# A change to a kernel

A Trainium2 kernel in Tile for eight cores. Each change is traced through the code before it is run; then its result is given, and at the end why.

## The inputs

From the reference program:

~~~python
D_MODEL = 1024
BATCH = 1
SEQ = 2048
DEPTH = 1
D_MIX = D_MODEL
D_MLSTM = D_MIX // 2
D_CONV = D_MIX - D_MLSTM
N_MLSTM_HEADS = 4
HEAD_DIM = D_MLSTM // N_MLSTM_HEADS
N_CONV_GROUPS = 4
CONV_GROUP_DIM = D_CONV // N_CONV_GROUPS
CONV_WIDTH = 31
QK_CONV_WIDTH = 4
CHUNK = 128
D_FF = 4 * D_MODEL
EPS = 1e-6
D_IN_PROJ = 4 * D_MLSTM + 2 * N_MLSTM_HEADS + 2 * D_CONV
kernel_name = "hybrid_mlstm_conformerconv_sqrelu_sandwich"
_drawn_inputs = setup_float32
def setup_float32(seed: int = 0) -> dict:
    key = jax.random.key(0)
    ks = jax.random.split(key, 20)
    f32 = jnp.float32
    def gain(k, shape):
        return (1.0 + 0.1 * jax.random.normal(k, shape)).astype(f32)
    def dense(k, shape, fan_in):
        return (jax.random.normal(k, shape) * fan_in ** -0.5).astype(f32)
    f_bias = jnp.linspace(3.0, 6.0, N_MLSTM_HEADS)[None, :] + 0.1 * jax.random.normal(ks[4], (DEPTH, N_MLSTM_HEADS))
    i_bias = 0.1 * jax.random.normal(ks[5], (DEPTH, N_MLSTM_HEADS))
    return {
        "x": jax.random.normal(ks[0], (BATCH, SEQ, D_MODEL), f32),
        "pre_mix_norm_w": gain(ks[1], (DEPTH, D_MODEL)),
        "w_in": dense(ks[2], (DEPTH, D_MODEL, D_IN_PROJ), D_MODEL),
        "qk_conv_w": dense(ks[3], (DEPTH, QK_CONV_WIDTH, 2 * D_MLSTM), QK_CONV_WIDTH),
        "qk_conv_b": (0.02 * jax.random.normal(ks[6], (DEPTH, 2 * D_MLSTM))).astype(f32),
        "gate_bias": jnp.concatenate([i_bias, f_bias], axis=-1).astype(f32),
        "mlstm_norm_w": gain(ks[7], (DEPTH, D_MLSTM)),
        "conv_w": dense(ks[8], (DEPTH, CONV_WIDTH, D_CONV), CONV_WIDTH),
        "conv_b": (0.02 * jax.random.normal(ks[9], (DEPTH, D_CONV))).astype(f32),
        "conv_norm_w": gain(ks[10], (DEPTH, D_CONV)),
        "conv_norm_b": (0.02 * jax.random.normal(ks[11], (DEPTH, D_CONV))).astype(f32),
        "w_out": dense(ks[12], (DEPTH, D_MIX, D_MODEL), D_MIX),
        "post_mix_norm_w": gain(ks[13], (DEPTH, D_MODEL)),
        "pre_mlp_norm_w": gain(ks[14], (DEPTH, D_MODEL)),
        "w_ff1": dense(ks[15], (DEPTH, D_MODEL, D_FF), D_MODEL),
        "w_ff2": dense(ks[16], (DEPTH, D_FF, D_MODEL), D_FF),
        "post_mlp_norm_w": gain(ks[17], (DEPTH, D_MODEL)),
    }
def setup_float32(seed=0):
    import zlib
    import numpy as np
    out = dict(_drawn_inputs(seed))
    spreads = {}
    factors = {'qk_conv_b': 4.72, 'conv_norm_b': 4.86}
    for name, (base, spread) in spreads.items():
        noise = np.random.default_rng([zlib.crc32(name.encode()), seed]).standard_normal(out[name].shape)
        drawn = base * np.exp(spread * noise) if base else spread * noise
        out[name] = __import__('jax').numpy.asarray(drawn.astype(out[name].dtype))
    for name, factor in factors.items():
        out[name] = (out[name] * factor).astype(out[name].dtype)
    return out
def setup_inputs():
    return {k: jnp.asarray(v).astype(jnp.bfloat16) for k, v in setup_float32(0).items()}
~~~

## The kernel

This version passes the check below. Parts that the changes do not touch are left out, as marked.

~~~python
import math
import numpy as np
import concourse.bass as bass
from concourse import mybir
from concourse.expressions import smax
from concourse.libnrt import PhysicalAddress
from concourse.replica_groups import get_dma_mask_from_physical, logical_to_physical_core_id
BF = mybir.dt.bfloat16
F32 = mybir.dt.float32
A = mybir.AluOpType
AF = mybir.ActivationFunctionType
ET = mybir.EngineType
EPS = 1e-6
GROUPS = [list(range(8))]
LNS = math.log(128.0 ** -0.5)
def input_shard_spec():
    return {}
def _bf16_table():
    t = np.zeros((128, 864), np.float32)
    t[:, 0:128] = np.eye(128)
    s = np.arange(128)
    t[:, 224:352] = np.where(s[:, None] > s[None, :], -1e30, 0.0)
    for h in range(4):
        for k in (h, 32 + h, 64 + h):
            t[k, 352 + 128 * h:352 + 128 * (h + 1)] = 1.0
    t[:, 128:192] = (s[:, None] % 64 == np.arange(64)[None, :])
    t[:, 192:224] = (s[:, None] % 32 == np.arange(32)[None, :])
    return t
def _rank_table():
    t = np.zeros((8, 128, 32), np.float32)
    for r in range(8):
        t[r, :, 0] = 1.0 if r > 0 else 0.0
        t[r, :, 8:16] = (np.arange(8) < r)[None, :]
        t[r, :, 16:24] = np.where(np.arange(8) < r, 0.0, -1e30)[None, :]
        t[r, :, 24:28] = (np.arange(128)[:, None] == np.arange(4)[None, :])
    return t.reshape(8 * 128, 32)
def kernel(tc, ins, outs):
    nc = tc.nc
    out = outs[0]
    V, S, P, T = nc.vector, nc.scalar, nc.gpsimd, nc.tensor
# ... lines 41 to 44 left out
    w_out = ins["w_out"][0].rearrange("(k p) e -> p k e", p=128)
# ... lines 46 to 54 left out
    ):
        sb = tc.alloc_tile_pool(name="act1", bufs=1)
        def mm(name, shape=(128, 512)):
            return pmm.tile(list(shape), F32, tag="mm", name=name)
        warm = cst.tile([128, 8], F32, name="warm")
        V.memset(warm[:], 0.0)
        S.activation(warm[:, 0:1], warm[:, 1:2], AF.Softplus)
        wz = wk.tile([128, 512], BF, tag="jk", bufs=2, name="wz")
        V.memset(wz[:], 0.0)
        cw = cst.tile([32, 512], BF, name="cw")
        V.memset(cw[:], 0.0)
        halfc = cst.tile([128, 8], F32, name="halfc")
        V.memset(halfc[:], -0.5)
        pid = nc.sync.partition_id()
        xt = [sb.tile([128, 1024], BF, name=f"x{j}") for j in range(2)]
        xh = sb.tile([32, 1024], BF, name="xh")
        for j in range(2):
            nc.sync.dma_start(out=xt[j][:], in_=x[0, bass.ds(pid * 256 + 128 * j, 128), :])
        nc.sync.dma_start(out=xh[:], in_=x[0, bass.ds(smax(pid * 256 - 32, 0), 32), :])
        rt = cst.tile([128, 32], F32, name="rt")
        nc.sync.dma_start(out=rt[:], in_=rt_d[bass.ds(pid * 128, 128), :])
        bi = cst.tile([128, 224], BF, name="bi")
        P.dma_start(out=bi[:], in_=bt_d[:, 0:224])
        ident, eye2, eye32 = bi[:, 0:128], bi[:, 128:192], bi[:, 192:224]
        def vec(nm):
            src = ins[nm][0]
            return src.rearrange("t (k p) -> (t k) p", p=128) if nm == "qk_conv_w" else src.rearrange("(k p) -> k p", p=128)
        vra = cst.tile([48, 128], BF, name="vra")
        vrb = cst.tile([24, 128], BF, name="vrb")
        for nm, o, n in (("pre_mix_norm_w", 0, 8), ("qk_conv_b", 8, 8), ("qk_conv_w", 16, 32)):
            P.dma_start(out=vra[o:o + n, :], in_=vec(nm))
        P.dma_start(out=cw[0:31, :], in_=ins["conv_w"][0])
        wg = cst.tile([128, 8, 8], BF, name="wg")
        nc.sync.dma_start(out=wg[:], in_=w_in[:, :, 2048:2056])
        def wload(src):
            t = wts.tile([128, 8, 512] if src.shape[1] == 8 else [128, 4, 1024], BF, tag="w", name="w")
            nc.sync.dma_start(out=t[:], in_=src)
            return t
        w_k = wload(w_in[:, :, 512:1024])
        gb = cst.tile([4, 2], BF, name="gb")
        nc.sync.dma_start(out=gb[:], in_=ins["gate_bias"][0].rearrange("(g h) -> h g", g=2))
        bt = cst.tile([128, 640], BF, name="bt")
        nc.sync.dma_start(out=bt[:], in_=bt_d[:, 224:864])
        maskneg = bt[:, 0:128]
        def sel(h):
            return bt[:, 128 + 128 * h:256 + 128 * h]
# ... lines 101 to 103 left out
        w_q = wload(w_in[:, :, 0:512])
# ... lines 105 to 107 left out
        def pw_half(out_, in_, n=1):
            P.tensor_tensor(out_, in_, halfc[0:in_.shape[0], 0:n], A.pow)
        pwm = mm("pwm")
        for _ in range(10):
            T.matmul(pwm[:], wz[:, 0:128], wz[:], start=True, stop=True)
        hA = sb.tile([128, 5, 290], BF, name="hA")
        hB = sb.tile([128, 3, 290], BF, name="hB")
        def hT(k, a, b):
            return hA[:, k, a:b] if k < 5 else hB[:, k - 5, a:b]
        vt = cst.tile([128, 48], F32, name="vt")
        vt2 = cst.tile([128, 24], F32, name="vt2")
# ... lines 119 to 123 left out
        def pn_sq(i):
            t, p, _ = xs[i]
            ss = wk.tile([128, 2], F32, tag="ss", bufs=3, name="ss")
            jk = wk.tile([128, 512], BF, tag="jk", bufs=2, name="jk")
            jk2 = wk.tile([128, 512], BF, tag="jk2", bufs=1, name="jk2")
            S.activation(jk[0:p, :], t[:, 0:512], AF.Square, scale=1.0 / 32, accum_out=ss[0:p, 0:1])
            V.scalar_tensor_tensor(jk2[0:p, :], t[:, 512:1024], 1.0 / 1024, t[:, 512:1024], A.mult, A.mult, accum_out=ss[0:p, 1:2])
            ms = wk.tile([128, 2], F32, tag="ms", bufs=3, name="ms")
# ... lines 132 to 136 left out
        def pn_x(i):
            t, p, _ = xs[i]
            xq = wk.tile([128, 1024], BF, tag="xn", name="xq")
            V.tensor_scalar(xq[0:p, :], t[:], msq[i][0:p, 1:2], None, A.mult)
            xqs.append(xq)
        def pn_t(i):
            _, p, _ = xs[i]
            tp = ptp.tile([128, 5, 128], BF, tag="tp", name="tp")
            tq = pmm.tile([128, 3, 128], BF, tag="mm", name="tq")
            for k in range(8):
                dst = tp[:, k, 0:p] if k < 5 else tq[:, k - 5, 0:p]
                T.transpose(dst, xqs[i][0:p, 128 * k:128 * (k + 1)], bi[0:p, 0:p])
            tps.append((tp, tq))
        def pn_e(i):
            _, p, off = xs[i]
            for k in range(5, 8):
                S.activation(hB[:, k - 5, off:off + p], tps[i][1][:, k - 5, 0:p], AF.Copy, scale=pmw[:, k:k + 1])
            V.tensor_tensor(hA[:, :, off:off + p], tps[i][0][:, :, 0:p], pmw[:, 0:5].unsqueeze(2).to_broadcast([128, 5, p]), A.mult)
        pn_sq(0)
        pn_sq(1)
        pv = ptp.tile([128, 1024], BF, tag="tp", name="pv")
# ... lines 158 to 162 left out
        for b in range(16):
            for s in range(4):
                T.matmul(pw[32 * s:32 * s + 32, b, :], cw[:, 32 * b:32 * b + 32], bi[0:32, 8 * s:8 * s + 8], start=True, stop=True, tile_position=(0, 32 * s))
        pn_x(1)
        pn_t(1)
        pn_sq(2)
        pn_e(0)
        pn_x(2)
        pn_e(1)
        pn_t(2)
        pn_e(2)
        w2c = cst.tile([128, 16, 8], BF, name="w2c")
        S.activation(w2c[:], pw[:], AF.Copy, scale=0.5)
        WD = cst.tile([128, 16, 8, 32], BF, name="WD")
        def wd(g):
            P.tensor_tensor(WD[:, 4 * g:4 * g + 4].rearrange("p a b c -> p (a b) c"), eye32.unsqueeze(1).to_broadcast([128, 32, 32]),
                            w2c[:, 4 * g:4 * g + 4].rearrange("p a b -> p (a b)").unsqueeze(2).to_broadcast([128, 32, 32]), A.mult)
        I4 = rt[0:4, 24:28]
        gbf = cst.tile([4, 2], F32, name="gbf")
        gbn = cst.tile([4, 1], F32, name="gbn")
        zer = sb.tile([4, 256], F32, name="zer")
        P.memset(zer[:], 0.0)
        P.tensor_copy(gbf[:], gb[:])
        P.tensor_scalar(gbn[:], gbf[:, 1:2], -1.0, None, A.mult)
        pay = sb.tile([128, 4, 130], BF, name="pay")
        P.memset(pay[:], 0.0)
        R = sb.tile([128, 256], BF, name="R")
        P.memset(R[:], 0.0)
        va = sb.tile([128, 2, 4, 130], BF, name="va")
        P.memset(va[:, :, :, 128:130], 1.0)
        u = sb.tile([128, 4, 290], BF, name="u")
        P.memset(u[:, :, 288:290], 0.0)
        US = sb.tile([128, 16, 266], BF, name="US")
        ones4 = cst.tile([4, 128], F32, name="ones4")
        P.memset(ones4[:], 1.0)
        lns = cst.tile([128, 1], F32, name="lns")
        P.memset(lns[:], LNS)
        def row(name, n=256):
            return sb.tile([4, n], F32, name=name)
        pgi, pgf = mm("pgi", (4, 256)), mm("pgf", (4, 256))
        for c in range(2):
            for (pg, c0) in ((pgf, 4), (pgi, 0)):
                for k in range(8):
                    T.matmul(pg[:, 128 * c:128 * c + 128], wg[:, k, c0:c0 + 4], hT(k, 32 + 128 * c, 160 + 128 * c), start=(k == 0), stop=(k == 7))
        sp, nb, aa, mm_ = (row(n) for n in ("sp", "nb", "aa", "mm_"))
        S.activation(sp[:], pgf[:], AF.Softplus, scale=-1.0, bias=gbn[:])
        V.tensor_tensor_scan(nb[:], sp[:], zer[:], 0.0, A.add, A.add)
        V.scalar_tensor_tensor(aa[:], pgi[:], gbf[:, 0:1], nb[:], A.add, A.add)
        V.tensor_tensor_scan(mm_[:], aa[:], aa[:], -1e30, A.max, A.max)
        sw, wrow = row("sw"), row("wrow")
        V.tensor_scalar(sw[:], aa[:], mm_[:, 255:256], None, A.subtract)
        S.activation(wrow[:], sw[:], AF.Exp)
        gpay = sb.tile([4, 2], F32, name="gpay")
        P.tensor_tensor(gpay[:, 0:1], mm_[:, 255:256], nb[:, 255:256], A.subtract)
        P.tensor_scalar(gpay[:, 1:2], nb[:, 255:256], -1.0, None, A.mult)
        gev = sb.tile([4, 8, 2], F32, name="gev")
        every = sb.tile([128, 8, 520], BF, name="every")
        r1, r2 = row("r1"), row("r2")
        hi, mi = sb.tile([4, 256], BF, name="hi"), sb.tile([4, 256], BF, name="mi")
        P.tensor_scalar(hi[:], mm_[:], -1.0, None, A.mult)
# ... lines 223 to 228 left out
        def qk_mm(w, h, ch, eng):
            ps = mm("pqk")
            for k in range(8):
                T.matmul(ps[:, 0:259], w[:, k, 128 * h:128 * (h + 1)], hT(k, 29, 288), start=(k == 0), stop=(k == 7))
            z = wk.tile([128, 256], F32, tag="z", bufs=6, name="z")
            S.activation(z[:], ps[:, 0:256], AF.Identity, scale=qcw[:, ch:ch + 1], bias=qcb[:, ch:ch + 1])
            for j in range(1, 4):
                eng.scalar_tensor_tensor(z[:], ps[:, j:j + 256], qcw[:, 8 * j + ch:8 * j + ch + 1], z[:], A.mult, A.add)
            return z
        kT = sb.tile([128, 4, 256], BF, name="kT")
        qT = sb.tile([128, 4, 256], BF, name="qT")
        zk = [qk_mm(w_k, h, 4 + h, V) for h in range(4)]
        wd(0)
        for c in range(2):
# ... lines 243 to 245 left out
            if c == 0:
                for h in range(2):
                    S.activation(kT[:, h, :], zk[h][:], AF.Silu)
            S.copy(va[:, c, :, 0:128], ps[:].rearrange("p (h e) -> p h e", h=4))
        for h in range(2, 4):
            S.activation(kT[:, h, :], zk[h][:], AF.Silu)
        pc = mm("pc")
        for c in range(2):
            T.matmul(pc[:, 8 * c:8 * c + 4], aa[:, 128 * c:128 * c + 128], I4, start=True, stop=True)
            T.matmul(pc[:, 8 * c + 4:8 * c + 8], wrow[:, 128 * c:128 * c + 128], I4, start=True, stop=True)
        pv2 = ptp.tile([128, 1024], BF, tag="tp", name="pv2")
        T.transpose(pv2[:, 0:24], vrb[:], bi[0:24, 0:24])
        acol = sb.tile([128, 2, 8], F32, name="acol")
        V.tensor_copy(acol[:].rearrange("p a b -> p (a b)"), pc[:, 0:16])
        S.copy(vt2[:], pv2[:, 0:24])
        zq = [qk_mm(w_q, h, h, V) for h in range(2)]
        kw = sb.tile([128, 2, 4, 128], BF, name="kw")
        for c in range(2):
            tp = ptp.tile([128, 8, 128], BF, tag="tp", name="tpk")
            for h in range(4):
                T.transpose(tp[:, h, :], kT[:, h, 128 * c:128 * c + 128], ident)
            V.tensor_tensor(kw[:, c, :, :], tp[:, 0:4, :], acol[:, c, 4:8].unsqueeze(2).to_broadcast([128, 4, 128]), A.mult)
        zq += [qk_mm(w_q, h, h, V) for h in range(2, 4)]
        for hp in range(2):
            ps = mm("pst")
            for h2 in range(2):
                h = 2 * hp + h2
                for c in range(2):
                    T.matmul(ps[:, 129 * h2:129 * h2 + 129], kw[:, c, h, :], va[:, c, h, 0:129], start=(c == 0), stop=(c == 1))
            S.copy(pay[:, 2 * hp:2 * hp + 2, 0:129], ps[:, 0:258].rearrange("p (h e) -> p h e", h=2))
        for h in range(4):
            S.activation(qT[:, h, :], zq[h][:], AF.Silu)
        with tc.collective(replica_groups=GROUPS, shared_outs=[gev[:], every[:]], sems=2) as cc:
            i0 = cc.remote_dma_broadcast_einops(gev[:], gpay[:], remote_sem=cc.sems[0], repeat="R p f -> S p R f")
# ... lines 280 to 285 left out
        def vg(g):
            pga, pva = mm("pga"), mm("pva")
            for (ps, w) in ((pga, w_ga), (pva, w_va)):
                for k in range(8):
                    T.matmul(ps[:, 0:288], w[:, k, 128 * g:128 * (g + 1)], hT(k, 0, 288), start=(k == 0), stop=(k == 7))
            th = wk.tile([128, 288], BF, tag="th", name="th")
            S.activation(th[:], pga[:, 0:288], AF.Tanh, scale=0.5)
            V.scalar_tensor_tensor(u[:, g, 0:288], th[:], 1.0, pva[:, 0:288], A.add, A.mult)
        def shift(g):
            for s in range(4):
                for b in range(4):
                    nc.sync.dma_start(out=US[32 * s:32 * s + 32, 4 * g + b:4 * g + b + 5:4, :], in_=u[32 * b:32 * b + 32, g:g + 2, 8 * s:8 * s + 266])
        for g in range(2):
            vg(g)
        shift(0)
        pre, wl, suml, msk = (sb.tile([4, 8], F32, name=n) for n in ("pre", "wl", "suml", "msk"))
        Bv, Mv = gev[:, :, 1], gev[:, :, 0]
        z8 = cst.tile([4, 8], F32, name="z8")
# ... lines 304 to 306 left out
        pr = sb.tile([4, 2], F32, name="pr")
        V.tensor_reduce(pr[:, 0:1], msk[:], mybir.AxisListType.X, A.add)
        V.tensor_tensor(wl[:], Mv, pre[:], A.subtract)
        V.scalar_tensor_tensor(wl[:], wl[:], pr[:, 0:1], rt[0:4, 16:24], A.add, A.add)
        V.tensor_reduce(pr[:, 1:2], wl[:], mybir.AxisListType.X, A.max)
        V.tensor_tensor(pr[:, 1:2], pr[:, 1:2], pr[:, 0:1], A.max)
        wexp = sb.tile([4, 8], F32, name="wexp")
        V.tensor_scalar(suml[:], wl[:], pr[:, 1:2], None, A.subtract)
        mt, al, be, em = (row(n) for n in ("mt", "al", "be", "em"))
        t1, t2, t3 = r1, r2, sw
        V.tensor_scalar(mt[:], mm_[:], pr[:, 1:2], None, A.max)
        V.tensor_tensor(t1[:], mm_[:], mt[:], A.subtract)
        V.tensor_scalar(t3[:], mt[:], pr[:, 1:2], None, A.subtract)
        V.tensor_tensor(t2[:], nb[:], mt[:], A.subtract)
        V.tensor_scalar(t2[:], t2[:], 80.0, None, A.min)
        for g in range(2, 4):
            vg(g)
        shift(2)
        gate_t = cst.tile([1, 8], BF, name="gate_t")
        nc.sync.dma_start(out=gate_t[:], in_=every[0:1, 7, 0:8])
        w_ou = [wload(w_out[:, :, 512 * i:512 * (i + 1)]) for i in range(2)]
        xr = cst.tile([128, 4, 512], BF, name="xr")
        wpost = cst.tile([128, 512], BF, name="wpost")
        wpost2 = cst.tile([128, 512], BF, name="wpost2")
        for h in range(2):
            nc.sync.dma_start(out=xr[64 * h:64 * h + 64, :, :], in_=x[0, bass.ds(pid * 256, 256), 512 * h:512 * h + 512].rearrange("(t p) f -> p t f", p=64))
            nc.sync.dma_start(out=wpost[64 * h:64 * h + 64, :], in_=ins["post_mix_norm_w"][0:1, 512 * h:512 * h + 512].to_broadcast([64, 512]))
            nc.sync.dma_start(out=wpost2[64 * h:64 * h + 64, :], in_=ins["post_mlp_norm_w"][0:1, 512 * h:512 * h + 512].to_broadcast([64, 512]))
        w_1 = [wload(w1v[:, :, 512 * i:512 * (i + 1)]) for i in range(8)]
        w_2 = [wload(w2v[:, 4 * i:4 * i + 4, :]) for i in range(8)]
        S.activation(wexp[:], suml[:], AF.Exp)
        S.activation(al[:], t1[:], AF.Exp, bias=lns[0:4, :])
        S.activation(be[:], t3[:], AF.Exp, scale=-1.0, bias=lns[0:4, :])
        S.activation(em[:], t2[:], AF.Exp)
        wdg = sb.tile([4, 8, 4], F32, name="wdg")
        V.tensor_tensor(wdg[:], wexp[:].unsqueeze(2).to_broadcast([4, 8, 4]), I4.unsqueeze(1).to_broadcast([4, 8, 4]), A.mult)
        EE = []
        for h in range(4):
            pe = mm("pe")
            T.matmul(pe[:, 0:256], sel(h), R[:, 0:256], start=True, stop=False)
            T.matmul(pe[:, 0:128], ident, maskneg, start=False, stop=True)
            T.matmul(pe[:, 256:384], sel(h), R[:, 128:256], start=True, stop=False)
            T.matmul(pe[:, 256:384], ident, maskneg, start=False, stop=True)
            E = sb.tile([128, 384], BF, name=f"E{h}")
            S.activation(E[:, 0:256], pe[:, 0:256], AF.Exp, bias=acol[:, 0, h:h + 1])
            S.activation(E[:, 256:384], pe[:, 256:384], AF.Exp, bias=acol[:, 1, h:h + 1])
            EE.append(E)
        pc2 = mm("pc2")
        T.matmul(pc2[:, 24:56], ones4[:], wdg[:].rearrange("p a b -> p (a b)"), start=True, stop=True)
        for c in range(2):
            for i, rr in enumerate((al, be, em)):
                T.matmul(pc2[:, 12 * c + 4 * i:12 * c + 4 * i + 4], rr[:, 128 * c:128 * c + 128], I4, start=True, stop=True)
        abe = sb.tile([128, 64], F32, name="abe")
        V.tensor_copy(abe[:, 0:56], pc2[:, 0:56])
        def abc(c, i, h=0, n=1):
            return abe[:, 12 * c + 4 * i + h:12 * c + 4 * i + h + n]
        for h in range(4):
            for r in range(7):
                o = i = every[:, r, 130 * h:130 * h + 130]
                wc = abe[:, 24 + 4 * r + h:25 + 4 * r + h]
                if h == 3 or (h == 1 and r % 2):
                    S.activation(o, i, AF.Copy, scale=wc)
                else:
                    V.tensor_scalar(o, i, wc, None, A.mult)
        EP = []
        for h in range(4):
            ps = mm("psc")
            T.matmul(ps[:, 0:256], kT[:, h, 0:128], qT[:, h, :], start=True, stop=True)
            T.matmul(ps[:, 256:384], kT[:, h, 128:256], qT[:, h, 128:256], start=True, stop=True)
            V.tensor_tensor(EE[h][:], ps[:, 0:384], EE[h][:], A.mult)
            EP.append(EE[h])
        tho = sb.tile([128, 2, 512], BF, name="tho")
        def ogate(c):
            ps = mm("po")
            for k in range(8):
                T.matmul(ps[:], hT(k, 32 + 128 * c, 160 + 128 * c), w_o[:, k, :], start=(k == 0), stop=(k == 7))
            S.activation(tho[:, c, :], ps[:], AF.Tanh, scale=0.5)
        cvb = sb.tile([128, 4, 256], BF, name="cvb")
        def dconv(g):
            ps = mm("pcv", (128, 256))
            for j in range(8):
                for b in range(4):
                    T.matmul(ps[32 * b:32 * b + 32, :], WD[:, 4 * g + b, j, :], US[:, 4 * g + b, 2 + j:258 + j], start=(j == 0), stop=(j == 7), tile_position=(0, 32 * b))
            S.activation(cvb[:, g, :], ps[:], AF.Identity, bias=cbv[:, g:g + 1])
        def cvtr(c):
            tp = ptp.tile([128, 4, 128], BF, tag="tp", name="tpv")
            for g in range(4):
                T.transpose(tp[:, g, :], cvb[:, g, 128 * c:128 * c + 128], ident)
            return tp
        yT = cst.tile([128, 8, 256], BF, name="yT")
        def conv_norm(c, ps):
            st = wk.tile([128, 4, 6], F32, tag="cst_", name="st")
            mv = wk.tile([128, 4, 2], F32, tag="cmv_", name="mv")
            for g in range(4):
                V.bn_stats(st[:, g, :], ps[:, g, :])
            for g in range(4):
                V.bn_aggr(mv[:, g, :], st[:, g, :])
            rs = wk.tile([128, 12], F32, tag="rs", name="rs")
            V.tensor_scalar(rs[:, 0:4], mv[:, :, 1], EPS, None, A.add)
            pw_half(rs[:, 4:8], rs[:, 0:4], 4)
            P.tensor_tensor(rs[:, 8:12], mv[:, :, 0], rs[:, 4:8], A.mult)
            P.tensor_scalar(rs[:, 8:12], rs[:, 8:12], -1.0, None, A.mult)
            zc = wk.tile([128, 512], BF, tag="zc", name="zc")
            for g in range(4):
                S.activation(zc[:, 128 * g:128 * g + 128], ps[:, g, :], AF.Identity, scale=rs[:, 4 + g:5 + g], bias=rs[:, 8 + g:9 + g])
            return zc
        def conv_out(c, zc):
            tp = ptp.tile([128, 8, 128], BF, tag="tp", name="tpc")
            for g in range(4):
                T.transpose(tp[:, g, :], zc[:, 128 * g:128 * g + 128], ident)
            for g in range(4):
                S.activation(yT[:, 4 + g, 128 * c:128 * c + 128], tp[:, g, :], AF.Silu, bias=cnb[:, g:g + 1], scale=cnw[:, g:g + 1])
        for g in range(4):
            dconv(g)
        ptv0 = cvtr(0)
        zc0 = conv_norm(0, ptv0)
        Cin = sb.tile([128, 4, 130], BF, name="Cin")
        for hp in range(2):
            pci = mm("pci")
            for r in range(7):
                T.matmul(pci[:, 0:260], ident, every[:, r, 260 * hp:260 * hp + 260], start=(r == 0), stop=(r == 6))
            V.tensor_copy(Cin[:, 2 * hp:2 * hp + 2, :].rearrange("p b e -> p (b e)"), pci[:, 0:260])
        num = sb.tile([128, 2, 4, 130], F32, name="num")
        for h in range(4):
            pin, pit = mm("pin", (128, 2, 130)), mm("pit", (128, 2, 130))
            T.matmul(pit[:, 0, 0:129], EP[h][:, 0:128], va[:, 0, h, 0:129], start=True, stop=True)
            T.matmul(pit[:, 1, 0:129], EP[h][:, 128:256], va[:, 0, h, 0:129], start=True, stop=False)
            T.matmul(pit[:, 1, 0:129], EP[h][:, 256:384], va[:, 1, h, 0:129], start=False, stop=True)
            for c in range(2):
                T.matmul(pin[:, c, 0:129], qT[:, h, 128 * c:128 * c + 128], Cin[:, h, 0:129], start=True, stop=True)
            for c in range(2):
                tmp = wk.tile([128, 130], F32, tag="tmp", bufs=4, name="tmp")
                S.activation(tmp[:, 0:129], pin[:, c, 0:129], AF.Copy, scale=abc(c, 1, h))
                V.scalar_tensor_tensor(num[:, c, h, 0:129], pit[:, c, 0:129], abc(c, 0, h), tmp[:, 0:129], A.mult, A.add)
        ogate(0)
        conv_out(0, zc0)
        ptv1 = cvtr(1)
        ogate(1)
        def head_stats(c):
            st = wk.tile([128, 4, 6], F32, tag="cst_", name="st2")
            mv = wk.tile([128, 4, 2], F32, tag="cmv_", name="mv2")
            for h in range(4):
                V.bn_stats(st[:, h, :], num[:, c, h, 0:128])
            dn = wk.tile([128, 4], F32, tag="dn", name="dn")
            V.scalar_tensor_tensor(dn[:], num[:, c, :, 128], -1.0, num[:, c, :, 128], A.mult, A.max)
            for h in range(4):
                V.bn_aggr(mv[:, h, :], st[:, h, :])
            V.tensor_tensor(dn[:], dn[:], abc(c, 2, 0, 4), A.max)
            V.reciprocal(dn[:], dn[:])
            v2 = wk.tile([128, 16], F32, tag="vr2", name="v2")
            V.tensor_tensor(v2[:, 0:4], dn[:], dn[:], A.mult)
            V.tensor_tensor(v2[:, 0:4], v2[:, 0:4], mv[:, :, 1], A.mult)
            V.tensor_scalar(v2[:, 0:4], v2[:, 0:4], EPS, None, A.add)
            pw_half(v2[:, 4:8], v2[:, 0:4], 4)
            P.tensor_tensor(v2[:, 8:12], v2[:, 4:8], dn[:], A.mult)
            P.tensor_tensor(v2[:, 12:16], mv[:, :, 0], v2[:, 8:12], A.mult)
            P.tensor_scalar(v2[:, 12:16], v2[:, 12:16], -1.0, None, A.mult)
            hn = wk.tile([128, 512], BF, tag="hn", name="hn")
            for h in range(4):
                S.activation(hn[:, 128 * h:128 * h + 128], num[:, c, h, 0:128], AF.Identity, scale=v2[:, 8 + h:9 + h], bias=v2[:, 12 + h:13 + h])
            return hn
        def head_gate(c, hn):
            ym = wk.tile([128, 512], BF, tag="ym", bufs=1, name="ym")
            V.scalar_tensor_tensor(ym[:], tho[:, c, :], 1.0, hn[:], A.add, A.mult)
            return ym
        def head_out(c, ym):
            tp = ptp.tile([128, 8, 128], BF, tag="tp", name="tpy")
            for h in range(4):
                T.transpose(tp[:, h, :], ym[:, 128 * h:128 * h + 128], ident)
            V.scalar_tensor_tensor(yT[:, 0:4, 128 * c:128 * c + 128], tp[:, 0:4, :], 0.5, mlw.unsqueeze(2).to_broadcast([128, 4, 128]), A.mult, A.mult)
        x1 = [cst.tile([128, 512], BF, name=f"x1_{t}") for t in range(4)]
        h2T = cst.tile([128, 8, 256], BF, name="h2T")
        pairm = cst.tile([128, 2, 64], F32, name="pairm")
        P.tensor_copy(pairm[:], eye2.unsqueeze(1).to_broadcast([128, 2, 64]))
        ssx = cst.tile([128, 4], F32, name="ssx")
        def pair_sum(ss, n=1):
            pp = ptp.tile([128, 512], F32, tag="tp", name="pp")
            T.matmul(pp[:, 0:n], pairm[:].rearrange("p a b -> p (a b)"), ss, start=True, stop=True)
            return pp[:, 0:n]
        def wout_mm(t, ps, ks):
            for k in ks:
                for i in range(2):
                    T.matmul(ps[64 * i:64 * i + 64, :], yT[:, k, 64 * t:64 * t + 64], w_ou[i][:, k, :], start=(k == 4), stop=(k == 3), tile_position=(0, 64 * i))
        def post_a(ps):
            ss = wk.tile([128, 1], F32, tag="ssp", bufs=3, name="ssp")
            jk = wk.tile([128, 512], BF, tag="jk", bufs=2, name="jkp")
            S.activation(jk[:], ps[:], AF.Square, scale=1.0 / 32, accum_out=ss[:])
            return ss
        def wout_post(t, ps, ss):
            pp = pair_sum(ss[:])
            ms = wk.tile([128, 2], F32, tag="ms", bufs=3, name="msp")
            V.tensor_scalar(ms[:, 0:1], pp, EPS, None, A.add)
            pw_half(ms[:, 1:2], ms[:, 0:1])
            tt = wk.tile([128, 512], BF, tag="tt", name="tt")
            V.scalar_tensor_tensor(tt[:], ps[:], ms[:, 1:2], wpost[:], A.mult, A.mult)
            V.tensor_tensor(x1[t][:], tt[:], xr[:, t, :], A.add)
            jk = wk.tile([128, 512], BF, tag="jk", bufs=2, name="jkx")
            S.activation(jk[:], x1[t][:], AF.Square, scale=1.0 / 32, accum_out=ssx[:, t:t + 1])
        def wout_tr(t):
            tp = ptp.tile([128, 4, 2, 64], BF, tag="tp", name="tp2")
            for k in range(4):
                T.transpose(tp[:, k].rearrange("p a b -> p (a b)"), x1[t][:, 128 * k:128 * (k + 1)], ident)
            V.tensor_tensor(h2T[:, :, 64 * t:64 * t + 64].rearrange("p (h k) t -> p h k t", h=2), tp[:].rearrange("p k h t -> p h k t"),
                            pmlp.rearrange("p (h k) -> p h k", h=2).unsqueeze(3).to_broadcast([128, 2, 4, 64]), A.mult)
        hn0 = head_stats(0)
        hn1 = head_stats(1)
        ym0 = head_gate(0, hn0)
        zc1 = conv_norm(1, ptv1)
        po = [mm("pwo") for _ in range(2)]
        so = [None] * 4
        order = (4, 5, 6, 7, 0, 1, 2, 3)
        wout_mm(0, po[0], order[:4])
        wout_mm(1, po[1], order[:4])
        head_out(0, ym0)
        ym1 = head_gate(1, hn1)
        wout_mm(0, po[0], order[4:])
        so[0] = post_a(po[0])
        conv_out(1, zc1)
        wout_mm(1, po[1], order[4:])
        so[1] = post_a(po[1])
        head_out(1, ym1)
        po.append(mm("pwo"))
        wout_mm(2, po[2], order[:4])
        wout_post(0, po[0], so[0])
        wout_mm(2, po[2], order[4:])
        so[2] = post_a(po[2])
        po.append(mm("pwo"))
        wout_mm(3, po[3], order[:4])
        wout_post(1, po[1], so[1])
        wout_tr(0)
        wout_mm(3, po[3], order[4:])
        so[3] = post_a(po[3])
        wout_post(2, po[2], so[2])
        wout_tr(1)
        sb.release()
        sb = tc.alloc_tile_pool(name="act2", bufs=1, reuse_waits="tile")
        a2T = sb.tile([128, 32, 256], BF, name="a2T")
        def ff1(f, c0, n):
            ps = mm("pf")
            for k in range(8):
                T.matmul(ps[:, 0:n], w_1[f // 4][:, k, 128 * (f % 4):128 * (f % 4) + 128], h2T[:, k, c0:c0 + n], start=(k == 0), stop=(k == 7))
            rl = wk.tile([128, 256], BF, tag="rl", bufs=3, name="rl")
            S.activation(rl[:, 0:n], ps[:, 0:n], AF.Relu)
            V.tensor_tensor(a2T[:, f, c0:c0 + n], rl[:, 0:n], rl[:, 0:n], A.mult)
# ... lines 551 to 560 left out
        r2 = cst.tile([128, 4], F32, name="r2sq")
        r4 = cst.tile([128, 4], F32, name="r4")
# ... lines 563 to 569 left out
        land = sb.tile([128, 4, 8, 512], BF, name="land")
        fins = [sb.tile([128, 512], BF, name=f"fin{t}") for t in range(4)]
        def ff2_mm(t, ps, fs):
            for f in fs:
                for i in range(2):
                    T.matmul(ps[64 * i:64 * i + 64, :], a2T[:, f, 64 * t:64 * t + 64], w_2[f // 4][:, f % 4, 512 * i:512 * i + 512], start=(f == 0), stop=(f == 31), tile_position=(0, 64 * i))
        def ff2_post(t, ps, ss):
            pp = pair_sum(ss[:])
            q = wk.tile([128, 8], F32, tag="nq", name="nq")
# ... lines 579 to 587 left out
            tt = wk.tile([128, 512], BF, tag="tt", name="tt2")
# ... lines 589 to 623 left out
def _np_bf16(a):
    import ml_dtypes
    return a.astype(ml_dtypes.bfloat16)
~~~

## The check

Each version is built for the chip and then run in the instruction-level simulator with its race detector on. The run must end, and the outputs must be finite and agree with the reference within bounds. A version can fail by a data race, a semaphore race, a deadlock, NaN or inf, wrong values, a read of memory that it has not written, or a refusal by the build. The simulator fills memory that was never written with NaN and refuses most reads of bytes that still belong to an earlier tile. Tile gives a tile its slot at its first write; tiles of one tag take their slots in the order in which the code first writes them, while other ready work may be reordered; a deadlock over slots is found when the kernel is built.

## Change 1, to the kernel above

~~~diff
--- before.py
+++ after.py
@@ -27,13 +27,16 @@
     t[:, 192:224] = (s[:, None] % 32 == np.arange(32)[None, :])
     return t
 def _rank_table():
-    t = np.zeros((8, 128, 32), np.float32)
+    t = np.zeros((8, 128, 48), np.float32)
     for r in range(8):
         t[r, :, 0] = 1.0 if r > 0 else 0.0
         t[r, :, 8:16] = (np.arange(8) < r)[None, :]
         t[r, :, 16:24] = np.where(np.arange(8) < r, 0.0, -1e30)[None, :]
+        for q in range(3):
+            for h in range(4):
+                t[r, 32 * q + h, 32 + 4 * q + h] = 1.0
         t[r, :, 24:28] = (np.arange(128)[:, None] == np.arange(4)[None, :])
-    return t.reshape(8 * 128, 32)
+    return t.reshape(8 * 128, 48)
 def kernel(tc, ins, outs):
     nc = tc.nc
     out = outs[0]
@@ -71,7 +74,7 @@
         for j in range(2):
             nc.sync.dma_start(out=xt[j][:], in_=x[0, bass.ds(pid * 256 + 128 * j, 128), :])
         nc.sync.dma_start(out=xh[:], in_=x[0, bass.ds(smax(pid * 256 - 32, 0), 32), :])
-        rt = cst.tile([128, 32], F32, name="rt")
+        rt = cst.tile([128, 48], F32, name="rt")
         nc.sync.dma_start(out=rt[:], in_=rt_d[bass.ds(pid * 128, 128), :])
         bi = cst.tile([128, 224], BF, name="bi")
         P.dma_start(out=bi[:], in_=bt_d[:, 0:224])
@@ -169,8 +172,6 @@
         pn_e(0)
         pn_x(2)
         pn_e(1)
-        pn_t(2)
-        pn_e(2)
         w2c = cst.tile([128, 16, 8], BF, name="w2c")
         S.activation(w2c[:], pw[:], AF.Copy, scale=0.5)
         WD = cst.tile([128, 16, 8, 32], BF, name="WD")
@@ -178,6 +179,7 @@
             P.tensor_tensor(WD[:, 4 * g:4 * g + 4].rearrange("p a b c -> p (a b) c"), eye32.unsqueeze(1).to_broadcast([128, 32, 32]),
                             w2c[:, 4 * g:4 * g + 4].rearrange("p a b -> p (a b)").unsqueeze(2).to_broadcast([128, 32, 32]), A.mult)
         I4 = rt[0:4, 24:28]
+        S12 = rt[0:68, 32:44]
         gbf = cst.tile([4, 2], F32, name="gbf")
         gbn = cst.tile([4, 1], F32, name="gbn")
         zer = sb.tile([4, 256], F32, name="zer")
@@ -204,14 +206,21 @@
             for (pg, c0) in ((pgf, 4), (pgi, 0)):
                 for k in range(8):
                     T.matmul(pg[:, 128 * c:128 * c + 128], wg[:, k, c0:c0 + 4], hT(k, 32 + 128 * c, 160 + 128 * c), start=(k == 0), stop=(k == 7))
-        sp, nb, aa, mm_ = (row(n) for n in ("sp", "nb", "aa", "mm_"))
+        sp, nb, mm_ = (row(n) for n in ("sp", "nb", "mm_"))
+        pn_t(2)
+        pn_e(2)
+        stk = sb.tile([68, 256], F32, name="stk")
+        P.memset(stk[:], 0.0)
+        stk2 = sb.tile([68, 256], F32, name="stk2")
+        P.memset(stk2[:], 0.0)
+        aa, wrow = stk[0:4, :], stk[32:36, :]
         S.activation(sp[:], pgf[:], AF.Softplus, scale=-1.0, bias=gbn[:])
         V.tensor_tensor_scan(nb[:], sp[:], zer[:], 0.0, A.add, A.add)
-        V.scalar_tensor_tensor(aa[:], pgi[:], gbf[:, 0:1], nb[:], A.add, A.add)
-        V.tensor_tensor_scan(mm_[:], aa[:], aa[:], -1e30, A.max, A.max)
-        sw, wrow = row("sw"), row("wrow")
-        V.tensor_scalar(sw[:], aa[:], mm_[:, 255:256], None, A.subtract)
-        S.activation(wrow[:], sw[:], AF.Exp)
+        V.scalar_tensor_tensor(aa, pgi[:], gbf[:, 0:1], nb[:], A.add, A.add)
+        V.tensor_tensor_scan(mm_[:], aa, aa, -1e30, A.max, A.max)
+        sw = row("sw")
+        V.tensor_scalar(sw[:], aa, mm_[:, 255:256], None, A.subtract)
+        S.activation(wrow, sw[:], AF.Exp)
         gpay = sb.tile([4, 2], F32, name="gpay")
         P.tensor_tensor(gpay[:, 0:1], mm_[:, 255:256], nb[:, 255:256], A.subtract)
         P.tensor_scalar(gpay[:, 1:2], nb[:, 255:256], -1.0, None, A.mult)
@@ -251,21 +260,19 @@
             S.activation(kT[:, h, :], zk[h][:], AF.Silu)
         pc = mm("pc")
         for c in range(2):
-            T.matmul(pc[:, 8 * c:8 * c + 4], aa[:, 128 * c:128 * c + 128], I4, start=True, stop=True)
-            T.matmul(pc[:, 8 * c + 4:8 * c + 8], wrow[:, 128 * c:128 * c + 128], I4, start=True, stop=True)
+            T.matmul(pc[:, 8 * c:8 * c + 8], stk[0:36, 128 * c:128 * c + 128], S12[0:36, 0:8], start=True, stop=True)
         pv2 = ptp.tile([128, 1024], BF, tag="tp", name="pv2")
         T.transpose(pv2[:, 0:24], vrb[:], bi[0:24, 0:24])
         acol = sb.tile([128, 2, 8], F32, name="acol")
         V.tensor_copy(acol[:].rearrange("p a b -> p (a b)"), pc[:, 0:16])
         S.copy(vt2[:], pv2[:, 0:24])
-        zq = [qk_mm(w_q, h, h, V) for h in range(2)]
         kw = sb.tile([128, 2, 4, 128], BF, name="kw")
         for c in range(2):
             tp = ptp.tile([128, 8, 128], BF, tag="tp", name="tpk")
             for h in range(4):
                 T.transpose(tp[:, h, :], kT[:, h, 128 * c:128 * c + 128], ident)
             V.tensor_tensor(kw[:, c, :, :], tp[:, 0:4, :], acol[:, c, 4:8].unsqueeze(2).to_broadcast([128, 4, 128]), A.mult)
-        zq += [qk_mm(w_q, h, h, V) for h in range(2, 4)]
+        zq = [qk_mm(w_q, h, h, V) for h in range(2)]
         for hp in range(2):
             ps = mm("pst")
             for h2 in range(2):
@@ -273,6 +280,7 @@
                 for c in range(2):
                     T.matmul(ps[:, 129 * h2:129 * h2 + 129], kw[:, c, h, :], va[:, c, h, 0:129], start=(c == 0), stop=(c == 1))
             S.copy(pay[:, 2 * hp:2 * hp + 2, 0:129], ps[:, 0:258].rearrange("p (h e) -> p h e", h=2))
+        zq += [qk_mm(w_q, h, h, V) for h in range(2, 4)]
         for h in range(4):
             S.activation(qT[:, h, :], zq[h][:], AF.Silu)
         with tc.collective(replica_groups=GROUPS, shared_outs=[gev[:], every[:]], sems=2) as cc:
@@ -291,10 +299,13 @@
             th = wk.tile([128, 288], BF, tag="th", name="th")
             S.activation(th[:], pga[:, 0:288], AF.Tanh, scale=0.5)
             V.scalar_tensor_tensor(u[:, g, 0:288], th[:], 1.0, pva[:, 0:288], A.add, A.mult)
+        uD = nc.dram_tensor("u_shift", [2, 256, 290], BF)
+        w_ou = [wload(w_out[:, :, 512 * i:512 * (i + 1)]) for i in range(2)]
         def shift(g):
+            d = uD[g // 2]
+            nc.sync.dma_start(out=d.rearrange("(g p) t -> p g t", p=128), in_=u[:, g:g + 2, :])
             for s in range(4):
-                for b in range(4):
-                    nc.sync.dma_start(out=US[32 * s:32 * s + 32, 4 * g + b:4 * g + b + 5:4, :], in_=u[32 * b:32 * b + 32, g:g + 2, 8 * s:8 * s + 266])
+                nc.sync.dma_start(out=US[32 * s:32 * s + 32, 4 * g:4 * g + 8, :], in_=d.rearrange("(k p) t -> p k t", p=32)[:, :, 8 * s:8 * s + 266])
         for g in range(2):
             vg(g)
         shift(0)
@@ -312,7 +323,8 @@
         V.tensor_tensor(pr[:, 1:2], pr[:, 1:2], pr[:, 0:1], A.max)
         wexp = sb.tile([4, 8], F32, name="wexp")
         V.tensor_scalar(suml[:], wl[:], pr[:, 1:2], None, A.subtract)
-        mt, al, be, em = (row(n) for n in ("mt", "al", "be", "em"))
+        mt = row("mt")
+        al, be, em = stk2[0:4, :], stk2[32:36, :], stk2[64:68, :]
         t1, t2, t3 = r1, r2, sw
         V.tensor_scalar(mt[:], mm_[:], pr[:, 1:2], None, A.max)
         V.tensor_tensor(t1[:], mm_[:], mt[:], A.subtract)
@@ -324,7 +336,6 @@
         shift(2)
         gate_t = cst.tile([1, 8], BF, name="gate_t")
         nc.sync.dma_start(out=gate_t[:], in_=every[0:1, 7, 0:8])
-        w_ou = [wload(w_out[:, :, 512 * i:512 * (i + 1)]) for i in range(2)]
         xr = cst.tile([128, 4, 512], BF, name="xr")
         wpost = cst.tile([128, 512], BF, name="wpost")
         wpost2 = cst.tile([128, 512], BF, name="wpost2")
@@ -335,9 +346,9 @@
         w_1 = [wload(w1v[:, :, 512 * i:512 * (i + 1)]) for i in range(8)]
         w_2 = [wload(w2v[:, 4 * i:4 * i + 4, :]) for i in range(8)]
         S.activation(wexp[:], suml[:], AF.Exp)
-        S.activation(al[:], t1[:], AF.Exp, bias=lns[0:4, :])
-        S.activation(be[:], t3[:], AF.Exp, scale=-1.0, bias=lns[0:4, :])
-        S.activation(em[:], t2[:], AF.Exp)
+        S.activation(al, t1[:], AF.Exp, bias=lns[0:4, :])
+        S.activation(be, t3[:], AF.Exp, scale=-1.0, bias=lns[0:4, :])
+        S.activation(em, t2[:], AF.Exp)
         wdg = sb.tile([4, 8, 4], F32, name="wdg")
         V.tensor_tensor(wdg[:], wexp[:].unsqueeze(2).to_broadcast([4, 8, 4]), I4.unsqueeze(1).to_broadcast([4, 8, 4]), A.mult)
         EE = []
@@ -354,12 +365,18 @@
         pc2 = mm("pc2")
         T.matmul(pc2[:, 24:56], ones4[:], wdg[:].rearrange("p a b -> p (a b)"), start=True, stop=True)
         for c in range(2):
-            for i, rr in enumerate((al, be, em)):
-                T.matmul(pc2[:, 12 * c + 4 * i:12 * c + 4 * i + 4], rr[:, 128 * c:128 * c + 128], I4, start=True, stop=True)
+            T.matmul(pc2[:, 12 * c:12 * c + 12], stk2[:, 128 * c:128 * c + 128], S12[:], start=True, stop=True)
         abe = sb.tile([128, 64], F32, name="abe")
         V.tensor_copy(abe[:, 0:56], pc2[:, 0:56])
         def abc(c, i, h=0, n=1):
             return abe[:, 12 * c + 4 * i + h:12 * c + 4 * i + h + n]
+        EP = []
+        for h in range(4):
+            ps = mm("psc")
+            T.matmul(ps[:, 0:256], kT[:, h, 0:128], qT[:, h, :], start=True, stop=True)
+            T.matmul(ps[:, 256:384], kT[:, h, 128:256], qT[:, h, 128:256], start=True, stop=True)
+            V.tensor_tensor(EE[h][:], ps[:, 0:384], EE[h][:], A.mult)
+            EP.append(EE[h])
         for h in range(4):
             for r in range(7):
                 o = i = every[:, r, 130 * h:130 * h + 130]
@@ -368,13 +385,6 @@
                     S.activation(o, i, AF.Copy, scale=wc)
                 else:
                     V.tensor_scalar(o, i, wc, None, A.mult)
-        EP = []
-        for h in range(4):
-            ps = mm("psc")
-            T.matmul(ps[:, 0:256], kT[:, h, 0:128], qT[:, h, :], start=True, stop=True)
-            T.matmul(ps[:, 256:384], kT[:, h, 128:256], qT[:, h, 128:256], start=True, stop=True)
-            V.tensor_tensor(EE[h][:], ps[:, 0:384], EE[h][:], A.mult)
-            EP.append(EE[h])
         tho = sb.tile([128, 2, 512], BF, name="tho")
         def ogate(c):
             ps = mm("po")
@@ -388,13 +398,11 @@
                 for b in range(4):
                     T.matmul(ps[32 * b:32 * b + 32, :], WD[:, 4 * g + b, j, :], US[:, 4 * g + b, 2 + j:258 + j], start=(j == 0), stop=(j == 7), tile_position=(0, 32 * b))
             S.activation(cvb[:, g, :], ps[:], AF.Identity, bias=cbv[:, g:g + 1])
-        def cvtr(c):
-            tp = ptp.tile([128, 4, 128], BF, tag="tp", name="tpv")
+        def cvtr(c, tp):
             for g in range(4):
-                T.transpose(tp[:, g, :], cvb[:, g, 128 * c:128 * c + 128], ident)
-            return tp
+                T.transpose(tp[:, 4 * c + g, :], cvb[:, g, 128 * c:128 * c + 128], ident)
         yT = cst.tile([128, 8, 256], BF, name="yT")
-        def conv_norm(c, ps):
+        def conv_stats(ps):
             st = wk.tile([128, 4, 6], F32, tag="cst_", name="st")
             mv = wk.tile([128, 4, 2], F32, tag="cmv_", name="mv")
             for g in range(4):
@@ -404,8 +412,9 @@
             rs = wk.tile([128, 12], F32, tag="rs", name="rs")
             V.tensor_scalar(rs[:, 0:4], mv[:, :, 1], EPS, None, A.add)
             pw_half(rs[:, 4:8], rs[:, 0:4], 4)
-            P.tensor_tensor(rs[:, 8:12], mv[:, :, 0], rs[:, 4:8], A.mult)
-            P.tensor_scalar(rs[:, 8:12], rs[:, 8:12], -1.0, None, A.mult)
+            return ps, mv, rs
+        def conv_apply(ps, mv, rs):
+            V.scalar_tensor_tensor(rs[:, 8:12], mv[:, :, 0], -1.0, rs[:, 4:8], A.mult, A.mult)
             zc = wk.tile([128, 512], BF, tag="zc", name="zc")
             for g in range(4):
                 S.activation(zc[:, 128 * g:128 * g + 128], ps[:, g, :], AF.Identity, scale=rs[:, 4 + g:5 + g], bias=rs[:, 8 + g:9 + g])
@@ -416,10 +425,8 @@
                 T.transpose(tp[:, g, :], zc[:, 128 * g:128 * g + 128], ident)
             for g in range(4):
                 S.activation(yT[:, 4 + g, 128 * c:128 * c + 128], tp[:, g, :], AF.Silu, bias=cnb[:, g:g + 1], scale=cnw[:, g:g + 1])
-        for g in range(4):
+        for g in range(2):
             dconv(g)
-        ptv0 = cvtr(0)
-        zc0 = conv_norm(0, ptv0)
         Cin = sb.tile([128, 4, 130], BF, name="Cin")
         for hp in range(2):
             pci = mm("pci")
@@ -438,10 +445,13 @@
                 tmp = wk.tile([128, 130], F32, tag="tmp", bufs=4, name="tmp")
                 S.activation(tmp[:, 0:129], pin[:, c, 0:129], AF.Copy, scale=abc(c, 1, h))
                 V.scalar_tensor_tensor(num[:, c, h, 0:129], pit[:, c, 0:129], abc(c, 0, h), tmp[:, 0:129], A.mult, A.add)
+        for g in range(2, 4):
+            dconv(g)
+        ptv = ptp.tile([128, 8, 128], BF, tag="tp", name="ptv")
+        cvtr(0, ptv)
+        cvtr(1, ptv)
+        ptv0, ptv1 = ptv[:, 0:4, :], ptv[:, 4:8, :]
         ogate(0)
-        conv_out(0, zc0)
-        ptv1 = cvtr(1)
-        ogate(1)
         def head_stats(c):
             st = wk.tile([128, 4, 6], F32, tag="cst_", name="st2")
             mv = wk.tile([128, 4, 2], F32, tag="cmv_", name="mv2")
@@ -458,12 +468,16 @@
             V.tensor_tensor(v2[:, 0:4], v2[:, 0:4], mv[:, :, 1], A.mult)
             V.tensor_scalar(v2[:, 0:4], v2[:, 0:4], EPS, None, A.add)
             pw_half(v2[:, 4:8], v2[:, 0:4], 4)
-            P.tensor_tensor(v2[:, 8:12], v2[:, 4:8], dn[:], A.mult)
-            P.tensor_tensor(v2[:, 12:16], mv[:, :, 0], v2[:, 8:12], A.mult)
-            P.tensor_scalar(v2[:, 12:16], v2[:, 12:16], -1.0, None, A.mult)
+            return mv, dn, v2
+        def head_apply(c, mv, dn, v2):
+            V.tensor_tensor(v2[:, 8:12], v2[:, 4:8], dn[:], A.mult)
+            V.scalar_tensor_tensor(v2[:, 12:16], mv[:, :, 0], -1.0, v2[:, 8:12], A.mult, A.mult)
             hn = wk.tile([128, 512], BF, tag="hn", name="hn")
             for h in range(4):
-                S.activation(hn[:, 128 * h:128 * h + 128], num[:, c, h, 0:128], AF.Identity, scale=v2[:, 8 + h:9 + h], bias=v2[:, 12 + h:13 + h])
+                if h % 2:
+                    V.tensor_scalar(hn[:, 128 * h:128 * h + 128], num[:, c, h, 0:128], v2[:, 8 + h:9 + h], v2[:, 12 + h:13 + h], A.mult, A.add)
+                else:
+                    S.activation(hn[:, 128 * h:128 * h + 128], num[:, c, h, 0:128], AF.Identity, scale=v2[:, 8 + h:9 + h], bias=v2[:, 12 + h:13 + h])
             return hn
         def head_gate(c, hn):
             ym = wk.tile([128, 512], BF, tag="ym", bufs=1, name="ym")
@@ -486,7 +500,7 @@
         def wout_mm(t, ps, ks):
             for k in ks:
                 for i in range(2):
-                    T.matmul(ps[64 * i:64 * i + 64, :], yT[:, k, 64 * t:64 * t + 64], w_ou[i][:, k, :], start=(k == 4), stop=(k == 3), tile_position=(0, 64 * i))
+                    T.matmul(ps[64 * i:64 * i + 64, :], yT[:, k, 64 * t:64 * t + 64], w_ou[i][:, k, :], start=(k == 0), stop=(k == 7), tile_position=(0, 64 * i))
         def post_a(ps):
             ss = wk.tile([128, 1], F32, tag="ssp", bufs=3, name="ssp")
             jk = wk.tile([128, 512], BF, tag="jk", bufs=2, name="jkp")
@@ -508,34 +522,39 @@
                 T.transpose(tp[:, k].rearrange("p a b -> p (a b)"), x1[t][:, 128 * k:128 * (k + 1)], ident)
             V.tensor_tensor(h2T[:, :, 64 * t:64 * t + 64].rearrange("p (h k) t -> p h k t", h=2), tp[:].rearrange("p k h t -> p h k t"),
                             pmlp.rearrange("p (h k) -> p h k", h=2).unsqueeze(3).to_broadcast([128, 2, 4, 64]), A.mult)
-        hn0 = head_stats(0)
-        hn1 = head_stats(1)
+        hs0 = head_stats(0)
+        hs1 = head_stats(1)
+        hn0 = head_apply(0, *hs0)
         ym0 = head_gate(0, hn0)
-        zc1 = conv_norm(1, ptv1)
-        po = [mm("pwo") for _ in range(2)]
+        cs0 = conv_stats(ptv0)
+        head_out(0, ym0)
+        ogate(1)
+        hn1 = head_apply(1, *hs1)
+        ym1 = head_gate(1, hn1)
+        zc0 = conv_apply(*cs0)
+        po = [mm("pwo") for _ in range(4)]
         so = [None] * 4
-        order = (4, 5, 6, 7, 0, 1, 2, 3)
+        order = (0, 1, 2, 3, 4, 5, 6, 7)
+        cs1 = conv_stats(ptv1)
         wout_mm(0, po[0], order[:4])
+        head_out(1, ym1)
         wout_mm(1, po[1], order[:4])
-        head_out(0, ym0)
-        ym1 = head_gate(1, hn1)
+        conv_out(0, zc0)
+        zc1 = conv_apply(*cs1)
+        wout_mm(2, po[2], order[:4])
+        wout_mm(3, po[3], order[:4])
         wout_mm(0, po[0], order[4:])
         so[0] = post_a(po[0])
         conv_out(1, zc1)
         wout_mm(1, po[1], order[4:])
         so[1] = post_a(po[1])
-        head_out(1, ym1)
-        po.append(mm("pwo"))
-        wout_mm(2, po[2], order[:4])
         wout_post(0, po[0], so[0])
         wout_mm(2, po[2], order[4:])
         so[2] = post_a(po[2])
-        po.append(mm("pwo"))
-        wout_mm(3, po[3], order[:4])
         wout_post(1, po[1], so[1])
-        wout_tr(0)
         wout_mm(3, po[3], order[4:])
         so[3] = post_a(po[3])
+        wout_tr(0)
         wout_post(2, po[2], so[2])
         wout_tr(1)
         sb.release()
~~~

### Trace

1. The hunks in order.
- `_rank_table` and `rt`: 32 to 48 columns, with a selector in 32:44.
- `pn_t(2)`, `pn_e(2)`: moved after the gate matmuls (tags `tp`, `mm`).
- `stk`, `stk2`: 68 x 256 F32; `aa`, `wrow`, `al`, `be`, `em` become slices at partitions 0, 32, 64.
- `pc`, `pc2`: one stacked matmul per chunk.
- `zq`: two pairs issued later (tag `z`, six slots).
- `uD`: new DRAM tensor; `shift` goes through it.
- `w_ou`: loaded before `shift(0)` (tag `w`).
- `EP` loop: before the scaling of `every`.
- `cvtr` fills one tile `ptv`; `conv_norm` and `head_stats` are split.
- `dconv(2..3)`, `ogate` and `wout_mm` reordered; four `pwo` tiles.

2. Does the selector pick the right rows? `t[r, 32 * q + h, 32 + 4 * q + h] = 1.0`: q=0 gives rows 0-3 to columns 0-3, q=1 rows 32-35 to 4-7, q=2 rows 64-67 to 8-11. `S12[0:36, 0:8]` holds the first two groups, so `pc[:, 8c:8c+8]` gets aa, then wrow, the layout `acol` reads. For `pc2`, K=68 and columns 12c..12c+11 give al, be, em, as `abc` indexes. The definition of `rt_d` is left out; the load of 128 rows matches a 48-column table.

3. Rows 4-31 and 36-63 enter the sums times zero, so NaN there would matter. `P.memset(stk[:], 0.0)` and the same for `stk2` cover all 68 partitions, and stand before the writes of the slices. The overlap orders them. Both memsets are SBUF, legal for GpSimd.

4. Are the shifted destinations legal? `S.activation(wrow, sw[:], AF.Exp)` reads partition 0 and writes 32-35; `em` writes 64-67. Four lanes at quadrant starts. Vector operations with two SBUF inputs (`aa, aa`) start both at 0, so the quadrant hang of the Trainium skill's VectorE page has no pair here. Five 1 KiB rows go, two come, so space falls.

5. In `pc2`, each `start=True` clears written-bits over the bank, according to the Trainium skill's PSUM page, but every group is a single matmul on disjoint columns (24:56, 0:12, 12:24) and data stays. Nothing accumulates across them.

6. Who needs the halo that `pn_e(2)` writes in columns 0:32? Gate matmuls read `hT(k, 32 + 128 * c, ...)`, so 32:288 only. `qk_mm` reads 29:288 and `vg` 0:288, both after the moved call. `tps` still gets index 2 third. `pn_x(2)` remains earlier, so `xqs[2]` exists.

7. Tag `z`: four zk tiles, then zq 0 and 1 fill six. zq 2 and 3 need zk slots; their readers, the `kT` Silu lines, do not depend on zq. No cycle.

8. Does the DRAM route keep the layout? The old code put u[32b+c, g+d, 8s+t] into US[32s+c, 4(g+d)+b, t]. New: row of `d` is 128d + 32b + c; `"(k p) t -> p k t"` with p=32 gives k = 4d+b, p = c. US slot 4g+k matches. Last trip s=3: 24:290, inside 290; columns 288:290 are the memset zeros. `shift(0)` uses `uD[0]`, `shift(2)` `uD[1]`: no WAR.

9. Is the read of `d` ordered after its write? Both are on sync, and the Trainium skill's DMA page denies that one queue orders them, so a semaphore wait is needed. Both instructions name the same tensor `uD` with overlapping access patterns, in program order write then read, inside the traced context; the RAW edge is what the framework derives from access history. That `uD` comes from `nc.dram_tensor` rather than a pool leaves doubt over whether its history is kept; no printed line bypasses tracking. Left as the main residual risk.

10. `w_ou` now precedes both shifts on sync and may wait for slots of tag `w`. Order within printed uses of the tag is unchanged. Slots of `w_k` and `w_q` free after `qk_mm`, which needs no shift. `gate_t` no longer precedes these two loads, but it supplied no data to them.

11. Moving `EP`: it reads `kT`, `qT`, `EE`, none written by the `every` scaling; Cin still follows the scaling.

12. `ptv` is 8 x 128 x 2 = 2048 bytes, exactly one bank. Could V (`conv_stats(ptv1)`) and S (`conv_apply(*cs0)`) meet in it? They read disjoint columns of one bank, which the skill counts as a collision. They are one tile, and the bank tracker serialises any two engines' accesses to one bank within a tensor. That closes it. Transposes overwrite, so the second `cvtr` leaves the first half's data alone.

13. Tag `tp` while `ptv` lives: tpy0, tpy1, tpc0 come before zc1 frees it. With one other slot free, each is consumed by its own V or S evacuation before the next; none waits on `ptv`. `cs1` needs neither of them.

14. Tags `cmv_`, `rs`, `zc`: order mv2(0), mv2(1), mv(cs0), mv(cs1). `head_apply(0)` is written before cs0 and `head_apply(1)` before cs1, so two slots suffice; zc0 is read by `conv_out(0)` before zc1. `ym` has one slot: `head_out(0)` reads ym0 before ym1 is written.

15. Algebra: rs[8:12] = mean * -1 * rstd, as before; v2[12:16] = -mean * v2[8:12], with v2[8:12] computed just above. Odd heads on V compute x*scale+bias with two F32 scalars, equal to Identity.

16. `wout_mm`: `start=(k == 0), stop=(k == 7)` fits order 0..7. The i halves write partitions 0-63 and 64-127, different quadrants, so neither start clears the other. Tiles t=0,1 read yT columns 0:128 from `head_out(0)` and `conv_out(0)`; t=2,3 read 128:256 from `head_out(1)`, written before `wout_mm(2, ...)`, and `conv_out(1)` before its `order[4:]`. Is each accumulator private? Four `pwo` tiles hold four slots of `mm`, whose count is left out; ogate(1) is evacuated earlier. Were there fewer slots, the post of po[0] does not depend on po[3].

17. `ssp` has three slots; so[3] follows `wout_post(0)`, which reads so[0]. `wout_tr(0)` and `wout_tr(1)` follow their x1 writers. `ogate(0)` and `ogate(1)` precede the head gates reading `tho`. `dconv(2..3)` follow `shift(2)`.

18. No printed line gives a certain fault. The riskiest access is the DRAM bounce in step 9, closed by `out=d.rearrange(...)` and the later `in_=d.rearrange(...)` naming the same tensor in order. The expected result is a pass, with an untracked DRAM hazard as the foremost alternative.

Verdict before the run: it passes the check (chance of passing: 72 in 100).

### Result

The version passed the check.

## Why change 1 passed

A near version deadlocked:

~~~text
concourse.bass_interp.DeadlockException: Deadlock detected!
Tile tpy_1142 (needed by I-1143, InstMatmult from kernel.py::489) is waiting for a slot of tag 'tp' of pool 'ptp' (bufs=2); all of that tag's slots are held by tpv_1054, tpv_1059.
Tile w_737 (needed by I-738, InstDMACopy from kernel.py::94) is waiting for a slot of tag 'w' (without tag= or offset=, a tile's tag is its name) of pool 'wts' (bufs=10); all of that tag's slots are held by w_162, w_592, w_594, w_723, w_725, w_727, w_729, w_731, w_733, w_735.
If the tiles on a line above must be live at the same time, raise bufs= for their tag or give some of them another tag.
[cut]
~~~

From that version to this one:

~~~diff
--- before.py
+++ after.py
@@ -399,9 +399,7 @@
                     T.matmul(ps[32 * b:32 * b + 32, :], WD[:, 4 * g + b, j, :], US[:, 4 * g + b, 2 + j:258 + j], start=(j == 0), stop=(j == 7), tile_position=(0, 32 * b))
             S.activation(cvb[:, g, :], ps[:], AF.Identity, bias=cbv[:, g:g + 1])
-        def cvtr(c):
-            tp = ptp.tile([128, 4, 128], BF, tag="tp", name="tpv")
+        def cvtr(c, tp):
             for g in range(4):
-                T.transpose(tp[:, g, :], cvb[:, g, 128 * c:128 * c + 128], ident)
-            return tp
+                T.transpose(tp[:, 4 * c + g, :], cvb[:, g, 128 * c:128 * c + 128], ident)
         yT = cst.tile([128, 8, 256], BF, name="yT")
         def conv_stats(ps):
@@ -450,6 +448,8 @@
         for g in range(2, 4):
             dconv(g)
-        ptv0 = cvtr(0)
-        ptv1 = cvtr(1)
+        ptv = ptp.tile([128, 8, 128], BF, tag="tp", name="ptv")
+        cvtr(0, ptv)
+        cvtr(1, ptv)
+        ptv0, ptv1 = ptv[:, 0:4, :], ptv[:, 4:8, :]
         ogate(0)
         def head_stats(c):
~~~

The easiest place to break is tag `tp`. While the convolution outputs wait in PSUM, `head_out(0, ym0)` needs a `tp` slot, and the message gives pool `ptp` bufs=2. The line `ptv = ptp.tile([128, 8, 128], BF, tag="tp", name="ptv")` puts both chunks into one tile, so the second slot serves tpy and tpc in turn. The tile fills one bank: 8 x 128 x 2 = 2048 bytes.

The near version made one tile per `cvtr` call. Its message says tpy waits while `tpv_1054` and `tpv_1059` hold all of the tag's slots.

The rest of the cycle is likely, as the message names no reader. The first tpv is free only after `conv_apply(*cs0)`, written after `head_gate(1, hn1)`. It takes no data from that gate, so through that gate the cycle closes only if the build kept the two in the written order. That gate needs `tho[:, 1, :]` from `ogate(1)`, whose matmuls are written after `head_out(0, ym0)`. It also needs the one `ym` slot, which `head_out(0, ym0)` must first release. The `w` line fits as a consequence: `w_162` is likely `w_o`, still held for `ogate(1)`.

The rule, that a tile gets its slot at its first write, comes from the check's text. The earlier passing kernel had two tpv tiles too, but wrote `conv_norm(0, ptv0)` and `conv_out(0, zc0)` before `cvtr(1)`, and `conv_norm(1, ptv1)` before `head_out(0, ym0)`.

On a chip. No chip run of this version is shown, and a pass in the simulator leaves that open.

The trace in hindsight. Step 13 decided it, by finding a second `tp` slot free beside `ptv`. Its "none waits on `ptv`" is false: tpc0 transposes `zc0`, which `conv_apply(*cs0)` computes from `ptv0`. This closes no cycle, because that call is written before `conv_out(0, zc0)` and needs no further `tp` slot.

The pool sizes were left out. Step 13 assumed the second slot, which the message confirms with bufs=2. Step 16's fallback for fewer `mm` slots rested on data dependence alone and left out that `wout_mm(3, po[3], order[:4])` is written before the matmuls that finish `po[0]`. Step 14's two slots were also a guess.

For the simulator, the pass settles step 9's doubt about the `uD` write and reads, and the unseen slot counts.

To carry over. When a change moves the readers of a PSUM tile later, count the tiles of its tag live at each new first write, and check whether the work that frees them is written behind the tile that waits.
